# A change to a kernel

A Trainium2 kernel in raw Bass. Each change is traced through the code before it is run; then its result is given, and at the end why.

## The inputs

From the reference program:

~~~python
D_MODEL = 2048
BATCH = 1
SEQ = 256
DEPTH = 1
CTX_LEN = 256
GRID_W = 64
MIX_W = 2 * D_MODEL
SSD_W = MIX_W // 2
SSD_HEADS = 32
SSD_HEAD_DIM = SSD_W // SSD_HEADS
SSD_GROUPS = 8
SSD_STATE = 128
SSD_CHUNK = 128
CONV_W = 5
MLP_W = MIX_W - SSD_W
MLP_GROUPS = 16
MLP_GROUP_DIM = MLP_W // MLP_GROUPS
MLP_CHUNK = 128
GN = SSD_GROUPS * SSD_STATE
XBC_W = SSD_W + 2 * GN
DT_W = 2 * SSD_HEADS
IN_W = XBC_W + DT_W + SSD_W + 3 * MLP_W
EPS = 1e-6
DEPTH_2 = 2
N_EVEN = (DEPTH_2 + 1) // 2
N_ODD = DEPTH_2 // 2
A_HEAD_DIM = 64
A_HEADS = D_MODEL // 128
A_KV_HEADS = A_HEADS // 8
A_WIDTH = A_HEADS * A_HEAD_DIM
A_KV_WIDTH = A_KV_HEADS * A_HEAD_DIM
WINDOW = 128
A_BLOCK = 128
ROPE_THETA = 10000.0
B_HEAD_DIM = 128
B_HEADS = (D_MODEL // 2) // B_HEAD_DIM
B_WIDTH = B_HEADS * B_HEAD_DIM
B_CHUNK = 16
LB_FLOOR = 1e-30
C_HEAD_DIM = 128
C_HEADS = D_MODEL // C_HEAD_DIM
C_WIDTH = C_HEADS * C_HEAD_DIM
C_BLOCK = 128
EVEN_IN = sum(EVEN_SPLITS)
EVEN_MIX = A_WIDTH + B_WIDTH
def setup_inputs(seed=0):
    out = dict(first_inputs(seed))
    for name, value in second_inputs(seed + 1).items():
        if name != "x":
            out[name + "_2"] = value
    return out
def setup_inputs(seed=0):
    import zlib
    import numpy as np
    out = dict(_drawn_inputs(seed))
    spreads = {}
    factors = {'ctx': 4.622,
     'c_ctx': 4.426,
     'b_ada': 4.169,
     'g_post': 3.173,
     'conv_b': 8.0,
     'd_skip': 5.058,
     'g_ssd': 4.526,
     'g_v': 8.0,
     'b_s': 5.33,
     'g_mlp': 4.696,
     'ln_even_2': 4.652,
     'q_norm_a_2': 8.0,
     'k_norm_a_2': 8.0,
     'sinks_a_2': 7.825,
     'g_norm_b_2': 7.903,
     'ln_odd_2': 5.619}
    for name, (base, spread) in spreads.items():
        noise = np.random.default_rng([zlib.crc32(name.encode()), seed]).standard_normal(out[name].shape)
        drawn = base * np.exp(spread * noise) if base else spread * noise
        out[name] = __import__('jax').numpy.asarray(drawn.astype(out[name].dtype))
    for name, factor in factors.items():
        out[name] = (out[name] * factor).astype(out[name].dtype)
    return out
~~~

## The kernel

This version passes the check below. Parts that the changes do not touch are left out, as marked.

~~~python
import numpy as np
import concourse.bass as bass
from concourse import mybir
from contextlib import ExitStack
F32 = mybir.dt.float32
F32R = mybir.dt.float32r
ALU = mybir.AluOpType
ACT = mybir.ActivationFunctionType
AX = mybir.AxisListType
P = 128
D = 2048
KT = D // P
SEQ = 256
NT = SEQ // P
EPS = 1e-6
NCOL = 512
UPC = 8
GPC = 4
GRID_W, ROWS = 64, 4
SSD_W, HEADS, HD, GROUPS, STATE = 2048, 32, 64, 8, 128
RH = HEADS // GROUPS
GN = GROUPS * STATE
XBC_W = SSD_W + 2 * GN
# ... lines 24 to 44 left out
for _t, _rows in enumerate(VEC_TILES):
    _r = 0
# ... lines 47 to 58 left out
def constants():
# ... lines 60 to 65 left out
    parts = {
# ... lines 67 to 71 left out
    base = np.concatenate([np.asarray(parts[n]).astype(f) for n, _ in CONST], 1)
    lev = [(t == q)]
    for l in range(1, LEVELS + 1):
        s = 2 ** l
# ... lines 76 to 82 stand in the diff
    ("AK", 1, "tok", 256), ("AQ", 2, "tok", 512), ("BI", 2, "tok", 512), ("BG", 2, "tok", 512), ("AG", 2, "tok", 512),
    ("O2", 4, "tok", 512),
    ("CQ0", 1, "feat", 512), ("CK0", 1, "feat", 512), ("CV0", 1, "tok", 512),
# ... lines 86 to 103 stand in the diff
    return (q % 2) * D + (q // 2) * NCOL
PAIR0 = {"BQ0": 1, "BQ1": 1, "AQ": 1, "BI": 1, "BG": 1, "AG": 1, "O2": 1, "CQ0": 1, "CV0": 1, "CG": 1, "O3": 1}
def pair_of(ph, j):
    return (j + PAIR0.get(ph, 0)) % 2
# ... lines 108 to 115 stand in the diff
LEV0, LEV1 = 20, 38
HEAD_BEAT = 65
HGRN_BEAT = 74
TURN_BEAT = (94, 96, 98, 99, 101, 103, 105, 106)
_users = sorted([(HEAD_BEAT + 2 * h, "scores", h) for h in range(A_H)] + [(HGRN_BEAT + 2 * g, "hgrn", g) for g in range(4)]
                + [(b, "turn", x) for x, b in enumerate(TURN_BEAT)])
# ... lines 122 to 129 left out
def two_blocks_kernel(nc, ins, out):
    chunk0, c = {}, 0
    before, told = {}, {}
    uses, tells = [0] * 4, [0] * 4
    for name, n, mode, _ in PHASES:
        chunk0[name] = c
# ... lines 136 to 142 left out
    mode_of = {name: mode for name, _, mode, _ in PHASES}
    ncol_of = {name: ncol for name, _, _, ncol in PHASES}
# ... lines 145 to 153 left out
    def at(name, kb, shape, dt=F32):
        t = nc.alloc_sbuf_tensor_at(name, shape, dt, offset=base + int(kb * 1024))
        return t
    RAW = at("raw", 0, [P, 4, 2, NCOL])
    RAW6 = at("raw_first", 160, [P, 6, 2, NCOL])
    WHI = at("w_hi", 16, [P, 4, 2, NCOL], F32R)
    WLO = at("w_lo", 32, [P, 4, 2, NCOL], F32R)
    HHI = at("h_hi", 48, [P, 2, KT, SEQ], F32R)
    HLO = at("h_lo", 80, [P, 2, KT, SEQ], F32R)
# ... lines 163 to 181 left out
    ADR = at("ada_rows", 120, [P, 4, SEQ])
    SEA = at("pick_sum", 124, [P, 2, 2])
    SC = at("c_wide", 190, [P, KT, 32])
    VR = at("vec_rows", 184, [P, 4, P])
    HF = at("h_f", 186, [P, 2, 2 * SEQ])
    BT = at("bT", 112, [P, GROUPS, SEQ])
    CT = at("cT", 120, [P, GROUPS, SEQ])
# ... lines 189 to 194 stand in the diff
    XC = at("x_ctx", 184, [P, NT, 512])
    BG = at("b_grp", 188, [P, NT, 2, P])
    AW = at("dt_tmp", 120, [P, 4, 4, 64])
    A2 = at("dt_a_twice", 126, [P, NT, 2, 64])
    DTC = at("dt_cols", 124, [64, 2 * SEQ])
# ... lines 200 to 263 left out
    ACC = [nc.alloc_psum_tensor(f"acc{b}", [P, 512], F32) for b in range(4)]
    SB = [nc.alloc_psum_tensor(f"side{b}", [P, 512], F32) for b in range(4)]
    ctx = ExitStack()
    with ctx:
# ... lines 268 to 272 left out
        raw_in = [sem(f"raw_in{s}") for s in range(4)]
        ada_in, ada_used, hh_ok = [sem(f"ada_in{s}") for s in range(6)], sem("ada_used"), sem("hh_ok")
        hi_ready, lo_ready, unit_used = sem("hi_ready"), sem("lo_ready"), sem("unit_used")
        acc_done = [sem(f"acc_done{b}") for b in range(3)]
        acc_free = [sem(f"acc_free{b}") for b in range(4)]
        vec_turned, vec_ok, ada_done, ada_ok, mod_ok = sem("vec_turned"), sem("vec_ok"), sem("ada_done"), sem("ada_ok"), sem("mod_ok")
        ssq_ok, std_ok, xn_ok = sem("ssq_ok"), sem("std_ok"), sem("xn_ok")
        turned, h_ok = sem("turned"), sem("h_ok")
        act_seq, dve_seq, pool_step = sem("act_seq"), sem("dve_seq"), sem("pool_step")
        dtc_ok, dt_turned = sem("dtc_ok"), sem("dt_turned")
        z_ok, conv_ok, silu_ok, t_done, t_free = sem("z_ok"), sem("conv_ok"), sem("silu_ok"), sem("t_done"), sem("t_free")
# ... lines 284 to 308 left out
        qk_ok, cv_ok, n3_ok, z_done, ab_ok, spm_ok, sum_done, w3_ok, oc_done, oc_ok = (sem(n) for n in (
            "qk_ok", "cv_ok", "n3_ok", "z_done", "ab_ok", "spm_ok", "sum_done", "w3_ok", "oc_done", "oc_ok"))
# ... lines 311 to 317 stand in the diff
        block = ctx.enter_context(nc.Block())
        class Seq:
# ... lines 320 to 333 left out
        w_of = {
# ... lines 335 to 338 left out
        w_of = {n: w.rearrange("(t p) n -> p t n", p=P) for n, w in w_of.items()}
# ... lines 340 to 354 left out
        def split_steps(eng, one, ph, c, j, mid, evict, last=False, before_evict=3):
            n, nn = ncol_of[ph], next_ncol(ph, j)
            for u in range(3, UPC):
                one(c, u, n)
                if u in mid:
                    mid[u]()
            for u in range(before_evict):
                if not last:
                    one(c + 1, u, nn)
                if UPC + u in mid:
                    mid[UPC + u]()
            evict()
        @block.sync
        def _(sp):
            sp.dma_start(CON[:, 0:P], dram["const_a"][:, 0:P]).then_inc(con_in, 16)
            for pos, (kind, q, u) in enumerate(LOADS):
                if kind == "ada":
                    n = 8 * q + u
                    if n >= 6:
                        sp.wait_ge(ada_used, n - 5)
# ... lines 375 to 383 stand in the diff
            def load(ph, c, j, src, col, n, kt0=0, side=None):
                if not isinstance(c, int):
                    col = sp.snap(col)
                for u in range(UPC):
                    sp.wait_ge(lo_ready, c * UPC + u - 3)
                    k = (kt0 + 2 * u) % (w_of[src].shape[1])
                    sp.dma_start(RAW[:, u % 4, :, 0:n],
                                 w_of[src][:, k:k + 2, bass.ds(col, n)]).then_inc(raw_in[u % 4], 16)
                    if side is not None:
                        side(u)
            def run(ph, src, col, n=NCOL, count=None):
                cnt = count_of[ph] if count is None else count
                if cnt <= 2:
                    for j in range(cnt):
                        load(ph, chunk0[ph] + j, j, src, col + j * NCOL, n)
# ... lines 399 to 406 stand in the diff
            cV = chunk0["V"]
            load("V", cV, 0, "w_in", off + 2 * D, NCOL)
            sp.wait_ge(bg_ok, 4)
            sp.dma_start(WS[:], dram["w_s"][0].rearrange("g q k -> q g k")).then_inc(ws_in, 16)
            sp.wait_ge(st_done, 8)
            sp.dma_start(GV[:], dram["g_v"][0].partition_broadcast(P)).then_inc(gv_in, 16)
# ... lines 413 to 419 left out
            def gate_load(b):
                for n in range(32):
                    if GATE_BEAT[n] == b:
                        if n >= 3:
                            sp.wait_ge(gate_used, n - 2)
                        col = 2 * D + (n // 8) * NCOL
                        sp.dma_start(GS[:, n % 3], w_of["w_ada"][:, 2 * (n % 8):2 * (n % 8) + 2, col:col + NCOL]
                                     ).then_inc(gate_in[n % 3], 16)
            sp.wait_ge(h_turned, 8)
            for j in range(1, 8):
                if j == 2:
                    sp.dma_start(XR[:], dram["x"][0].rearrange("(t p) d -> p t d", p=P)).then_inc(xr_in, 16)
# ... lines 432 to 434 left out
            for name, at_, n in (("q_norm_a_2", 0, 64), ("k_norm_a_2", 64, 64), ("sinks_a_2", 128, 16)):
                sp.dma_start(NB[:, at_:at_ + n], dram[name][0].partition_broadcast(P)).then_inc(nb_in, 16)
            sp.dma_start(GNC[:], dram["g_norm_b_2"].rearrange("o p -> p o")).then_inc(nb_in, 16)
            sp.wait_ge(x_ok, 8)
            sp.dma_start(HM[:], dram["const_b"].rearrange("p (l q) -> p l q", l=8)).then_inc(hm_in, 16)
# ... lines 440 to 454 left out
            for j in range(4):
                sp.wait_ge(x_ok, 2 * j + 18)
                sp.dma_start(out[0].rearrange("(t p) d -> p t d", p=P)[:, :, j * NCOL:(j + 1) * NCOL],
                             X1[:, :, j * NCOL:(j + 1) * NCOL]).then_inc(stored, 16)
            sp.wait_ge(stored, 64)
        @block.tensor
# ... lines 461 to 481 stand in the diff
                        for kk in range(2):
                            kt = 2 * u + kk
                            w = (WHI[:, s, kk, b4 * P:(b4 + 1) * P], WLO[:, s, kk, b4 * P:(b4 + 1) * P])
                            h = (HHI[:, 0, kt, :], HLO[:, 0, kt, :])
                            for m, (l, r) in enumerate(passes(w, h)):
                                o = nc.tensor.matmul(ACC[b][:, (b4 % 2) * SEQ:(b4 % 2 + 1) * SEQ], l, r,
                                                     start=first and kk == 0 and m == 0 and b4 % 2 == 0,
# ... lines 489 to 502 stand in the diff
                        for kk in range(2):
                            kt = (2 * u + kk + turn) % KT
                            h = tuple(H[:, kt, t * P:(t + 1) * P] for H in left(kt0))
                            w = (WHI[:, s, kk, 0:n], WLO[:, s, kk, 0:n])
                            for m, (l, r) in enumerate(passes(h, w)):
# ... lines 508 to 516 left out
            def chunk(ph, c, j, i=0, hooks={}, kt0=0, first=True, last=True, pair=None, mode=None, turn=0, ahead={}):
                mode = mode_of[ph] if mode is None else mode
                pair = pair_of(ph, j) if pair is None else pair
                for u in range(UPC):
                    if u == 0 and first:
                        for b in banks_of(ph, mode_of[ph], j + 1 if mode == "tok2" else j):
                            n = before[ph, j][b]
                            if n or not isinstance(i, int):
                                pe.wait_ge(acc_free[b], i + n)
                    lastu = last and u == UPC - 1
                    if u in ahead:
                        ahead[u]()
                    done = unit(ph, c, u, pair, first and u == 0, lastu, kt0, mode, turn)
                    done[-1][1].then_inc(unit_used, 1)
                    if u in hooks:
                        hooks[u]()
            pe.wait_ge(con_in, 48)
            nc.tensor.transpose(SB[0][:, 0:32], VR[0:32, 0, :], con("ident", 32)[:, 0:32]).then_inc(vec_turned, 1)
            def turn_vec():
                pe.wait_ge(bc_in, 64)
                pe.wait_ge(vec_in, 16 * 12)
                pe.wait_ge(vec_ok, 1)
                for t, r in enumerate(VEC_ROWS):
                    o = nc.tensor.transpose(SB[0][:, t * P:t * P + r], VR[0:r, t, :], con("ident", r)[:, 0:r])
                o.then_inc(vec_turned, 1)
            pe.wait_ge(sc_ok, 3)
# ... lines 543 to 551 stand in the diff
                        o = nc.tensor.matmul(b[x:x + 32, 0:SEQ], SC[:, 2 * u + kk, :], RAW6[:, n % 6, kk, half * SEQ:(half + 1) * SEQ],
                                             start=u == 0, stop=u == UPC - 1, tile_position=(0, x))
# ... lines 554 to 565 stand in the diff
                if kt == 0:
                    pe.wait_ge(xn_ok, 4)
                if kt >= 4:
                    pe.wait_ge(xt_dve if kt % 2 else xt_act, kt // 2 - 1)
                for t in range(4):
# ... lines 571 to 598 stand in the diff
            def turn_x(n, cb):
                pe.wait_ge(silu_ok, n + 1)
                pe.wait_ge(t_free, n - 3)
                for t in range(4):
                    o = nc.tensor.transpose(SB[cb][:, t * P:(t + 1) * P], CV[:, cb, t * P:(t + 1) * P], con("ident"))
# ... lines 604 to 634 left out
            def turn_dt():
                pe.wait_ge(dtc_ok, 1)
                pe.wait_ge(mod_ok, 4)
# ... lines 638 to 644 stand in the diff
            chunk("B1", chunk0["B1"], 0, hooks=hk)
            X0, C0 = chunk0["X"], chunk0["C"]
            hk = {3 + cb: (lambda cb=cb: turn_ctx_b(1, cb)) for cb in range(4)}
            hk[7] = lambda: (pe.wait_ge(t_free, 8), cums())
            chunk("X", X0, 0, hooks=hk)
# ... lines 650 to 743 left out
            def gate_rows(b):
                pe.wait_ge(mod_ok, 5 + b)
# ... lines 746 to 904 left out
            chunk("O2", C2 + cc, 0, kt0=1, turn=8, hooks=beats2(cc),
                  ahead={u: (lambda u=u: pe.wait_ge(y2_lo, 2 * u + 2)) for u in range(UPC)})
# ... lines 907 to 966 left out
            chunk("O3", C3 + 16, 0, kt0=KT, hooks=beats3(16),
                  ahead={u: (lambda u=u: pe.wait_ge(y2_lo, 16 + u + 1)) for u in range(UPC)})
            for j in range(1, 4):
                chunk("O3", C3 + 16 + j, j, kt0=KT)
        @block.scalar
# ... lines 972 to 978 stand in the diff
            vec_load(act, VEC_TILES[:1], 0, "c", con_in)
            act.wait_ge(vec_turned, 1)
            act.activation(VT[:, 0, 0:32], SB[0][:, 0:32], ACT.Silu).then_inc(vec_ok, 1)
            act.wait_ge(vec_ok, 1)
            act.copy(SC[:, :, 0:2], VT[:, 0, 0:32].rearrange("p (s k) -> p k s", s=2)).then_inc(sc_ok, 1)
            def vec_out():
# ... lines 985 to 989 left out
                act.copy(VT[:, 3, 0:rest[3]], SB[0][:, 3 * P:3 * P + rest[3]]).then_inc(vec_ok, 1)
                act.copy(IDR[:], con("ident"))
                act.copy(NEGR[:], CON[:, CAT["neg_f"]:CAT["neg_f"] + 256].rearrange("p (a b) -> p a b", a=2))
            def xt_out(kt):
                act.wait_ge(turned, kt + 1)
                act.copy(XT[:, :, kt, :], ACC[kt % 4][:].rearrange("p (a t) -> p a t", a=2)).then_inc(xt_act, 1)
# ... lines 996 to 1003 left out
            def modulate(kt):
                act.wait_ge(xt_dve if kt % 2 else xt_act, kt // 2 + 1)
                act.wait_ge(mod_ok, kt // 4 + 1)
                if kt >= 2:
                    act.wait_ge(h_ok, kt - 1)
                for dst in (HF[:, kt % 2, :].rearrange("p (a t) -> p a t", a=2), HHI[:, :, kt, :]):
                    for a in range(2):
# ... lines 1011 to 1022 stand in the diff
                for b4 in range(4):
                    b = 2 * (j % 2) + b4 // 2
                    full(act, ph, j, b)
                    act.wait_ge(conv_ok, n + b4 - 3)
                    act.copy(ZB[:, b4, 0:SEQ], ACC[b][:, (b4 % 2) * SEQ:(b4 % 2 + 1) * SEQ]).then_inc(z_ok, 1)
                    if b4 % 2:
                        act.wait_ge(z_ok, n + b4 + 1)
                        act.sem_inc(acc_free[b], 1)
            def silu_b(k, cb):
# ... lines 1032 to 1034 left out
                act.activation(CV[:, cb, SEQ:], CV[:, cb, SEQ:], ACT.Silu).then_inc(silu_ok, 1)
            def silu_x(n, cb):
                act.wait_ge(conv_ok, n + 1)
                act.activation(CV[:, cb, :], CV[:, cb, :], ACT.Silu).then_inc(silu_ok, 1)
            def silu_c(k, cb):
# ... lines 1040 to 1043 left out
                act.activation(CT[:, 4 * k + cb, :], CV[:, cb, 0:SEQ], ACT.Silu).then_inc(silu_ok, 1)
# ... lines 1045 to 1050 left out
            def cum_out():
                act.wait_ge(cums_done, 1)
                s = SB[2][:, 0:128].rearrange("p (t h) -> p t h", t=NT)
                act.copy(ACS[:, 0], s).then_inc(cums_ok, 1)
# ... lines 1055 to 1057 left out
                for r0 in (0, 32, 64, 96):
                    d = r0 // 32 % 2
                    o = act.copy(ART[r0:r0 + 32, :], SB[3][r0:r0 + 32, d * 256:(d + 1) * 256])
                o.then_inc(cums_ok, 1)
            def states_out(k):
                act.wait_ge(st_done, k * 2 + 1)
                for d in range(2):
# ... lines 1065 to 1076 stand in the diff
            vec_out()
# ... lines 1078 to 1093 stand in the diff
            split_steps(act, hi, "X", X0, 0, mid, H(evict_wide, 8, X0, 0, "X", 0))
            split_steps(act, hi, "X", X0 + 1, 1, {3: cum_out, **{4 + cb: H(silu_x, 8 + cb, cb) for cb in range(4)}},
                        H(evict_wide, 12, X0 + 1, 0, "X", 1))
# ... lines 1097 to 1099 left out
                split_steps(act, hi, "X", i + (X0 + 2), 0, mid, H(evict_wide, i * 4 + 16, 0, i, "X", 2))
            mid = {4 + cb: H(silu_x, 20 + cb, cb) for cb in range(4)}
            mid[3] = H(states_out, 2)
            split_steps(act, hi, "C", C0, 0, mid, H(evict_feat, 24, "C", 0))
            mid = {4 + cb: H(silu_c, 0, cb) for cb in range(4)}
            mid[3] = H(states_out, 3)
            split_steps(act, hi, "C", C0 + 1, 1, mid, H(evict_feat, 28, "C", 1))
            def acc_wait(ph, j, b, i=0):
                full(act, ph, j, b, i, 2)
            def v_out(j):
                for t in range(NT):
# ... lines 1111 to 1116 left out
                    act.sem_inc(acc_free[b], 1)
# ... lines 1118 to 1127 left out
            def cb_out(g):
                act.wait_ge(cb_done, g + 1)
                act.copy(CBS[:], SB[2][:].rearrange("p (k q) -> p k q", k=NT)).then_inc(cbs_ok, 1)
# ... lines 1131 to 1141 left out
            def gate_out(ph, j, i=0, n=0):
                for t in range(NT):
# ... lines 1144 to 1147 left out
                    act.activation(SG[:, t], ACC[b][:], ACT.Silu).then_inc(gate_ok, 1)
                    act.wait_ge(gate_ok, k + 1)
                    act.sem_inc(acc_free[b], 1)
# ... lines 1151 to 1165 left out
            def squares(src, ok, n_ok, col, done_, n_prev=0):
                act.wait_ge(ok, n_ok)
                for t in range(NT):
                    for q in range(4):
                        if n_prev + 4 * t + q:
                            act.wait_ge(done_, n_prev + 4 * t + q)
                        act.activation(DUMP[:], src[:, t, q * NCOL:(q + 1) * NCOL], ACT.Square,
                                       accum_out=STAT[:, col + 4 * t + q:col + 4 * t + q + 1]).then_inc(done_, 1)
# ... lines 1174 to 1176 left out
            def gate_row_out(b):
                act.wait_ge(gg_done, b + 1)
                act.copy(GG[:, b * NCOL:(b + 1) * NCOL], SB[b][:]).then_inc(gg_ok, 1)
# ... lines 1180 to 1256 left out
            def bf_out(hb):
# ... lines 1258 to 1260 left out
                for y in range(2):
                    b = 2 * pair_of(ph, 0) + y
                    acc_wait(ph, 0, b)
                    half = lambda T_: T_[:, hb, 2 * y:2 * y + 2, :].rearrange("p h t -> p (h t)")
# ... lines 1265 to 1267 left out
                    act.sem_inc(acc_free[b], 1)
# ... lines 1269 to 1276 left out
            def bq_out(hb):
                ph = f"BQ{hb}"
                for y in range(2):
# ... lines 1280 to 1287 left out
                    act.sem_inc(acc_free[b], 1)
# ... lines 1289 to 1299 left out
            def att_wide(hb):
                n = hb * 9 + 8
                act.wait_ge(at_done, n + 1)
                act.copy(AT8[:, hb], SB[2 * (n % 2)][:].rearrange("p (h q) -> p h q", h=4)).then_inc(aw_ok, 1)
            def ak_out():
                for t in range(NT):
# ... lines 1306 to 1308 left out
                    act.copy(AV[:, t, :], ACC[b][:, 128:256]).then_inc(aq_ok, 1)
                    act.wait_ge(aq_ok, t + 1)
                    act.sem_inc(acc_free[b], 1)
            def tok_out(ph, j, dst, s, n):
                for t in range(NT):
                    b = 2 * pair_of(ph, j) + t
                    acc_wait(ph, j, b)
                    act.copy(dst[:, t, j * NCOL:(j + 1) * NCOL], ACC[b][:]).then_inc(s, 1)
                    act.wait_ge(s, n + t + 1)
                    act.sem_inc(acc_free[b], 1)
# ... lines 1319 to 1324 left out
            def qt_out(n):
                act.wait_ge(aq_turned, n + 1)
                dst = KTT[:] if n == 0 else QT[:, 2 * n - 2:2 * n, :]
                act.copy(dst, SB[n % 4][0:64, :].rearrange("p (h t) -> p h t", h=2)).then_inc(qt_ok, 1)
# ... lines 1329 to 1334 left out
            def pt_out(h):
# ... lines 1336 to 1338 left out
                act.copy(PT[:, h % 2], SB[2 + h % 2][:, 0:384].rearrange("p (k q) -> p k q", k=3)).then_inc(pt_ok, 1)
# ... lines 1340 to 1348 left out
            def gate2(ph, j, n):
                for t in range(NT):
# ... lines 1351 to 1354 left out
                    act.activation(SG2[:, t], ACC[b][:], ACT.Silu).then_inc(gate_ok, 1)
                    act.wait_ge(gate_ok, n + t + 17)
                    act.sem_inc(acc_free[b], 1)
# ... lines 1358 to 1420 left out
            def quad_out(q, x):
# ... lines 1422 to 1424 left out
                for y in range(2):
# ... lines 1426 to 1434 left out
                    act.sem_inc(acc_free[b], 1)
# ... lines 1436 to 1448 left out
            def gate3(j):
                for t in range(NT):
# ... lines 1451 to 1454 left out
                    act.activation(SG3[:, t], ACC[b][:], ACT.Silu).then_inc(gate_ok, 1)
                    act.wait_ge(gate_ok, 2 * j + t + 25)
                    act.sem_inc(acc_free[b], 1)
            def y3_high(x):
                act.wait_ge(y2_turned, 8 + x + 1)
                act.copy(GHI[:, 2 * x:2 * x + 2, :].rearrange("p k t -> p (k t)"),
                         SB[2 + SIDE3_USER["turn", x] % 2][:]).then_inc(y2_hi, 1)
# ... lines 1462 to 1481 left out
            for j in range(4):
                split_steps(act, hi, "O3", C3 + 16 + j, j, {u: (lambda u=u: side3(8 * (16 + j) + u)) for u in range(3, 11)},
                            nothing, last=j == 3)
        @block.vector
        def _(dve):
            seq = Seq(dve, dve_seq)
            def lo(c, u, n):
                dve.wait_ge(hi_ready, c * UPC + (u + 1))
                dve.tensor_tensor(WLO[:, u % 4, :, 0:n], RAW[:, u % 4, :, 0:n],
                                  WHI[:, u % 4, :, 0:n].bitcast(F32), ALU.subtract).then_inc(lo_ready, 1)
            dve.sem_inc(gate_free, 2)
# ... lines 1493 to 1495 left out
            dve.tensor_tensor(SEA[:], pick[:, 0, :, 0:2], pick[:, 1, :, 0:2], ALU.add).then_inc(sc_ok, 1)
            def ada_out(q):
# ... lines 1498 to 1509 stand in the diff
                seq(o)
                k = slice(4 * r, 4 * r + 4)
                for s in range(2):
                    dve.tensor_copy(MOD[:, 2 + s, k], ADAV[:, k, s])
                    o = dve.scalar_tensor_tensor(MOD[:, s, k], ADAV[:, 16 + 4 * r:20 + 4 * r, s], 1.0,
                                                 vec("g_pre", 4 * r, 4), ALU.add, ALU.mult)
                o.then_inc(mod_ok, 1)
            def xt_out(kt):
                dve.wait_ge(turned, kt + 1)
                dve.tensor_copy(XT[:, :, kt, :], ACC[kt % 4][:].rearrange("p (a t) -> p a t", a=2)).then_inc(xt_dve, 1)
# ... lines 1520 to 1535 left out
            def gate_col_out(q):
# ... lines 1537 to 1540 left out
                dve.tensor_tensor(MOD[:, 4, s_], MOD[:, 5, s_], vec("g_post", 4 * q, 4), ALU.mult).then_inc(mod_ok, 1)
# ... lines 1542 to 1567 left out
                                  ALU.mult).then_inc(xn_ok, 1)
            def halve(kt):
# ... lines 1570 to 1595 stand in the diff
                    pass
# ... lines 1597 to 1603 stand in the diff
                steps = []
                for k in (0, 1, 3, 4):
# ... lines 1606 to 1652 left out
            def cum_in():
# ... lines 1654 to 1657 left out
                                      ART[r0:r0 + 32, :].bitcast(F32), ALU.subtract)
                dve.tensor_tensor(WCX[:], WCX[:], DTV[:, 2:4], ALU.mult).then_inc(cums_ok, 1)
# ... lines 1660 to 1672 stand in the diff
            for cb in range(4):
                f = H(b_out, 4 + cb, cb)
                mid[5 + cb] = both(mid[5 + cb], f) if 5 + cb in mid else f
            split_steps(dve, lo, "X", X0, 0, mid, lambda: None)
# ... lines 1677 to 1685 left out
            split_steps(dve, lo, "X", X0 + 1, 1, mid, lambda: None)
# ... lines 1687 to 1690 left out
                split_steps(dve, lo, "X", i + (X0 + 2), 0, mid, lambda: None)
# ... lines 1692 to 1694 left out
            split_steps(dve, lo, "C", C0, 0, mid, lambda: None)
            nothing = lambda: None
            split_steps(dve, lo, "C", C0 + 1, 1, {3 + cb: H(conv, 24 + cb, 24 + cb, cb, False) for cb in range(4)}, nothing)
# ... lines 1698 to 1714 left out
            def u_out(j, i=0):
                for t in range(NT):
# ... lines 1717 to 1723 left out
                    dve.sem_inc(acc_free[b], 1)
# ... lines 1725 to 1754 left out
            def gated(dst, ph, j, n, s):
# ... lines 1756 to 1761 left out
                if s is not None:
                    dve.wait_ge(gate_free, n + 4)
                    dve.sem_inc(s, 2)
# ... lines 1765 to 1821 left out
            def o_part(r):
                for t in range(NT):
# ... lines 1824 to 1827 left out
                    if r < 3:
                        dve.tensor_copy(O[:, t, s], ACC[b][:]).then_inc(o_ok, 1)
                    else:
                        dve.wait_ge(gg_ok, 4)
                        dve.tensor_tensor(O[:, t, s], ACC[b][:], GG[:, s], ALU.mult).then_inc(o_ok, 1)
                    dve.wait_ge(o_ok, 2 * r + t + 1)
                    dve.sem_inc(acc_free[b], 1)
# ... lines 1835 to 2084 left out
                dve.tensor_tensor(flat(GLO), SB[2 + SIDE3_USER["turn", x] % 2][:], flat(GHI).bitcast(F32),
                                  ALU.subtract).then_inc(y2_lo, 1)
# ... lines 2087 to 2181 left out
~~~

## The check

Each version is built for the chip and then run in the instruction-level simulator with its race detector on. The run must end, and the outputs must be finite and agree with the reference within bounds. A version can fail by a data race, a semaphore race, a deadlock, NaN or inf, wrong values, a read of memory that it has not written, or a refusal by the build. The simulator fills memory that was never written with NaN and refuses most reads of bytes that still belong to an earlier tile.

## Change 1, to the kernel above

~~~diff
--- before.py
+++ after.py
@@ -76,7 +76,7 @@
         lev.append((t // s == q // s) & (t % s < s // 2) & (q % s >= s // 2))
     return base, np.stack(lev, 1).astype(f).reshape(P, 8 * P)
 PHASES = [
-    ("B0", 1, "wide", 512), ("DT", 1, "dt", 64), ("B1", 1, "wide", 512), ("X", 4, "wide", 512), ("C", 2, "feat", 512),
+    ("B0", 1, "wide", 512), ("BD", 1, "pair", 320), ("B1", 1, "half", 256), ("X", 4, "wide", 512), ("C", 2, "feat", 512),
     ("V", 4, "tok", 512), ("U", 4, "tok", 512), ("M", 4, "tok", 512), ("S", 4, "tok", 512),
     ("O1", 8, "tok2", 512),
     ("BF0", 1, "feat", 512), ("BQ0", 1, "feat", 512), ("BF1", 1, "feat", 512), ("BQ1", 1, "feat", 512),
@@ -86,18 +86,18 @@
     ("CR", 9, "quad", 512), ("CG", 4, "tok", 512), ("O3", 4, "tok", 512),
 ]
 PREFIX = [("ada", q, u) for q in range(2) for u in range(UPC)]
-for _r in range(3):
-    _next = [("ada", q, u) for q in (2 * _r + 2, 2 * _r + 3) for u in range(UPC)]
-    _b = [("B0", 0, 2 * _r), ("B0", 0, 2 * _r + 1)]
-    PREFIX += _next[:12] + _b[:1] + (_next[12:15] + _b[1:] + _next[15:] if _r < 2 else _next[12:] + _b[1:])
-PREFIX += [("B0", 0, 6), ("B0", 0, 7)]
-B0_AT = [PREFIX.index(("B0", 0, u)) for u in range(UPC)]
+PREFIX += [("turn", 0, kt) for kt in range(8)] + [("cols", 0, 0)] + [("turn", 0, kt) for kt in range(8, KT)]
+for _r in range(1, 4):
+    _next = [("ada", q, u) for q in (2 * _r, 2 * _r + 1) for u in range(UPC)]
+    _m = [("w", 0, 4 * _r - 4 + x) for x in range(4)]
+    PREFIX += _next[:7] + _m[:1] + _next[7:12] + _m[1:2] + _next[12:]
+    PREFIX += _m[2:3] + [("cols", _r, 0)] + _m[3:] if _r < 3 else [("cols", _r, 0)] + _m[2:]
+PREFIX += [("w", 0, m) for m in range(12, 16)]
 LOADS = [x for x in PREFIX if x[0] == "ada"]
-for _u in range(UPC):
-    LOADS.insert(B0_AT[_u] - 8, ("B0", 0, _u))
-ADA_END = [PREFIX.index(("ada", q, UPC - 1)) for q in range(8)]
-ADA_TURN_AT = [ADA_END[2 * r + 1] + 2 for r in range(3)] + [ADA_END[7]]
-TURN_AT = [14 + kt // 2 for kt in range(KT)]
+for _m in range(16):
+    _at = len([x for x in PREFIX[:PREFIX.index(("w", 0, _m))] if x[0] in ("ada", "w")])
+    LOADS.insert(_at - 6, ("w", 0, _m))
+VEC_AT = 10
 GATE_BEAT = [11 + 3 * n // 2 for n in range(32)]
 GSUM_BEAT = [GATE_BEAT[8 * q + 7] for q in range(4)]
 def ada_col(q):
@@ -108,8 +108,10 @@
 def banks_of(ph, mode, j):
     if mode == "wide":
         return [0, 1, 2, 3]
-    if mode == "dt":
-        return [0]
+    if mode == "half":
+        return [0, 1]
+    if mode == "pair":
+        return []
     if mode == "tok2":
         return [] if j % 2 == 0 else [2 * (j // 2 % 2), 2 * (j // 2 % 2) + 1]
     return [2 * pair_of(ph, j), 2 * pair_of(ph, j) + 1]
@@ -189,6 +191,7 @@
     XW = at("x_w", 120, [P, 2, NT, 512])
     XH = at("x_h", 128, [P, NT, SSD_W])
     ST = at("states", 144, [P, 2, SSD_W])
+    ZB2 = at("z_more", 144, [P, 2, 512])
     BK = at("b_ctx", 160, [P, NT, GN])
     ZB = at("z_blk", 168, [P, 4, 512])
     CV = at("conv", 176, [P, 4, 512])
@@ -311,7 +314,7 @@
         stored = sem("stored")
         def full(eng, ph, j, b, i=0, step=1):
             if b == banks_of(ph, mode_of[ph], j)[-1]:
-                last = (chunk0[ph] + j + 1) * UPC
+                last = 2 * UPC - 1 if ph == "B0" else (chunk0[ph] + j + 1) * UPC
                 eng.wait_ge(unit_used, last if isinstance(i, int) and i == 0 else i * (step * UPC) + last)
             else:
                 eng.wait_ge(acc_done[b], told[ph, j][b] + 1 + i)
@@ -375,9 +378,14 @@
                     sp.dma_start(RAW6[:, n % 6], w_of["w_ada"][:, 2 * u:2 * u + 2, ada_col(q):ada_col(q) + NCOL]
                                  ).then_inc(ada_in[n % 6], 16)
                 else:
+                    k = u // 2 * 2
                     if u >= 4:
                         sp.wait_ge(lo_ready, u - 3)
-                    sp.dma_start(RAW[:, u % 4], w_of["w_in"][:, 2 * u:2 * u + 2, SSD_W:SSD_W + NCOL]).then_inc(raw_in[u % 4], 16)
+                    if u % 2:
+                        for o, col, n in ((0, SSD_W + NCOL, 256), (256, XBC_W, 64)):
+                            sp.dma_start(RAW[:, u % 4, :, o:o + n], w_of["w_in"][:, k:k + 2, col:col + n]).then_inc(raw_in[u % 4], 16)
+                    else:
+                        sp.dma_start(RAW[:, u % 4], w_of["w_in"][:, k:k + 2, SSD_W:SSD_W + NCOL]).then_inc(raw_in[u % 4], 16)
                 if pos in (3, 5):
                     sp.dma_start(XIN[:, (pos - 3) // 2], dram[("x", "ctx")[(pos - 3) // 2]][0].rearrange("(t p) d -> p t d", p=P)
                                  ).then_inc(x_in, 16)
@@ -399,8 +407,7 @@
                 else:
                     with sp.Fori(0, cnt) as j:
                         load(ph, j + chunk0[ph], j, src, j * NCOL + col, n)
-            run("DT", "w_in", XBC_W, 64)
-            run("B1", "w_in", SSD_W + NCOL)
+            run("B1", "w_in", SSD_W + NCOL + 256, 256)
             run("X", "w_in", 0)
             run("C", "w_in", SSD_W + GN)
             off = XBC_W + DT_W
@@ -461,21 +468,30 @@
         def _(pe):
             def passes(l, r):
                 return ((l[0], r[0]), (l[0], r[1]), (l[1], r[0]))
-            def unit(ph, c, u, pair, first, last, kt0=0, mode=None, turn=0):
+            def unit(ph, c, u, pair, first, last, kt0=0, mode=None, turn=0, m=None):
                 mode, n = mode_of[ph] if mode is None else mode, ncol_of.get(ph, NCOL)
-                pe.wait_ge(lo_ready, c * UPC + u + 1)
-                s = u % 4
+                pe.wait_ge(lo_ready, (c * UPC + u if m is None else m) + 1)
+                s = (u if m is None else m) % 4
                 done = []
-                if mode == "wide":
-                    for b in range(4):
+                if mode in ("wide", "half", "pair"):
+                    bank = SB[1:3] if mode == "pair" else ACC
+                    for b in range(4 if mode == "wide" else 2):
                         for kk in range(2):
                             kt = 2 * u + kk
                             w = (WHI[:, s, kk, b * P:(b + 1) * P], WLO[:, s, kk, b * P:(b + 1) * P])
                             h = (HHI[:, :, kt, :], HLO[:, :, kt, :])
-                            for m, (l, r) in enumerate(passes(w, h)):
-                                o = nc.tensor.matmul(ACC[b][:].rearrange("p (a t) -> p a t", a=2), l, r,
-                                                     start=first and kk == 0 and m == 0, stop=last and kk == 1 and m == 2)
+                            for x, (l, r) in enumerate(passes(w, h)):
+                                o = nc.tensor.matmul(bank[b][:].rearrange("p (a t) -> p a t", a=2), l, r,
+                                                     start=first and kk == 0 and x == 0, stop=last and kk == 1 and x == 2)
                         done.append((b, o))
+                    if mode == "pair":
+                        for kk in range(2):
+                            kt = 2 * u + kk
+                            w = (WHI[:, s, kk, 256:320], WLO[:, s, kk, 256:320])
+                            for x, (l, r) in enumerate(passes(w, (HHI[:, :, kt, :], HLO[:, :, kt, :]))):
+                                o = nc.tensor.matmul(SB[0][0:64, :].rearrange("p (a t) -> p a t", a=2), l, r,
+                                                     start=first and kk == 0 and x == 0, stop=last and kk == 1 and x == 2)
+                        done = [(0, o)]
                 elif mode == "feat":
                     for b4 in range(4):
                         b = 2 * pair + b4 // 2
@@ -489,14 +505,6 @@
                                                      stop=last and kk == 1 and m == 2, skip_group_check=True)
                         if b4 % 2:
                             done.append((b, o))
-                elif mode == "dt":
-                    for kk in range(2):
-                        kt = 2 * u + kk
-                        w = (WHI[:, s, kk, 0:n], WLO[:, s, kk, 0:n])
-                        for m, (l, r) in enumerate(passes(w, (HHI[:, :, kt, :], HLO[:, :, kt, :]))):
-                            o = nc.tensor.matmul(ACC[0][0:n, :].rearrange("p (a t) -> p a t", a=2), l, r,
-                                                 start=first and kk == 0 and m == 0, stop=last and kk == 1 and m == 2)
-                    done.append((0, o))
                 else:
                     for t in range(NT):
                         b = 2 * pair + t
@@ -543,9 +551,11 @@
             def ada(q, u):
                 n = 8 * q + u
                 pe.wait_ge(ada_in[n % 6], (n // 6 + 1) * 16)
-                if u == 0 and q >= 2:
-                    pe.wait_ge(ada_ok, q - 1)
-                b = SB[1 + q % 2]
+                if u == 0 and q:
+                    pe.wait_ge(ada_ok, q)
+                    if q % 2 == 0:
+                        pe.wait_ge(mod_ok, q // 2)
+                b = SB[3]
                 for kk in range(2):
                     for half in range(2):
                         x = 32 * (2 * kk + half)
@@ -554,12 +564,10 @@
                 o.then_inc(ada_used, 1)
             def ada_turn(r):
                 pe.wait_ge(ada_ok, 2 * r + 2)
-                if r:
-                    pe.wait_ge(mod_ok, r)
                 for q in (2 * r, 2 * r + 1):
                     for k in range(2):
                         b = ada_col(q) // P + k
-                        o = nc.tensor.matmul(SB[3][:, 0:64].rearrange("p (b s) -> p b s", s=2)[:, b:b + 3:2, :],
+                        o = nc.tensor.matmul(SB[3][:, 256:320].rearrange("p (b s) -> p b s", s=2)[:, b:b + 3:2, :],
                                              ADR[:, q % 4, k * P:(k + 1) * P], SEA[:], start=True, stop=True)
                 o.then_inc(ada_done, 1)
             def turn(kt):
@@ -571,28 +579,33 @@
                     o = nc.tensor.transpose(ACC[kt % 4][:, t * P:(t + 1) * P],
                                             XIN[:, t // 2, t % 2, kt * P:(kt + 1) * P], con("ident"))
                 o.then_inc(turned, 1)
-            for pos, (kind, q, u) in enumerate(PREFIX):
+            for pos, (kind, r, u) in enumerate(PREFIX):
                 if kind == "ada":
-                    ada(q, u)
+                    ada(r, u)
+                elif kind == "turn":
+                    turn(u)
+                elif kind == "cols":
+                    ada_turn(r)
                 else:
                     if u == 0:
                         pe.wait_ge(xt_act, KT // 2)
                         pe.wait_ge(xt_dve, KT // 2)
-                    pe.wait_ge(h_ok, 2 * u + 2)
-                    done = unit("B0", 0, u, 0, u == 0, u == UPC - 1)
+                    if u == 1:
+                        pe.wait_ge(vec_ok, 2)
+                    pe.wait_ge(h_ok, u // 2 * 2 + 2)
+                    done = unit("BD" if u % 2 else "B0", 0, u // 2, 0, u < 2, u >= 14, m=u)
                     done[-1][1].then_inc(unit_used, 1)
-                if pos == 10:
+                if pos == VEC_AT:
                     turn_vec()
-                if pos in ADA_TURN_AT:
-                    ada_turn(ADA_TURN_AT.index(pos))
-                for kt in range(KT):
-                    if pos == TURN_AT[kt]:
-                        turn(kt)
             def turn_ctx_b(k, cb):
                 n = 4 * k + cb
                 pe.wait_ge(silu_ok, n + 1)
                 if n >= 4:
                     pe.wait_ge(t_free, n - 3)
+                elif cb == 0:
+                    pe.wait_ge(dtc_ok, 1)
+                elif cb < 3:
+                    pe.wait_ge(z_ok, 4 + cb)
                 for t in range(NT):
                     o = nc.tensor.transpose(SB[cb][:, t * P:(t + 1) * P], CV[:, cb, SEQ + t * P:SEQ + (t + 1) * P], con("ident"))
                 o.then_inc(t_done, 1)
@@ -638,7 +651,6 @@
                 for t in range(4):
                     o = nc.tensor.transpose(SB[3][:, t * 64:(t + 1) * 64], DTC[:, t * P:(t + 1) * P], con("ident", 64)[:, 0:64])
                 o.then_inc(dt_turned, 1)
-            chunk("DT", chunk0["DT"], 0)
             hk = {3 + cb: (lambda cb=cb: turn_ctx_b(0, cb)) for cb in range(3)}
             hk[1] = turn_dt
             hk[6] = lambda: (pe.wait_ge(dtr_ok, 1), turn_ctx_b(0, 3))
@@ -972,7 +984,7 @@
         def _(act):
             seq = Seq(act, act_seq)
             def hi(c, u, n):
-                act.wait_ge(raw_in[u % 4], (c * 2 + (u // 4 + 1)) * 16)
+                act.wait_ge(raw_in[u % 4], (c * 2 + (u // 4 + 1)) * 16 + (u % 2) * 64)
                 if not (isinstance(c, int) and c * UPC + u < 4):
                     act.wait_ge(unit_used, c * UPC + (u - 3))
                 act.copy(WHI[:, u % 4, :, 0:n], RAW[:, u % 4, :, 0:n]).then_inc(hi_ready, 1)
@@ -1011,12 +1023,17 @@
                         o = act.activation(dst[:, a], XT[:, a, kt, :], ACT.Identity, scale=MOD[:, a, kt:kt + 1],
                                            bias=MOD[:, 2 + a, kt:kt + 1])
                 o.then_inc(hh_ok, 1)
+            def evict_pair():
+                act.wait_ge(unit_used, 2 * UPC)
+                for b in range(2):
+                    act.copy(ZB2[:, b, :], SB[1 + b][:]).then_inc(z_ok, 1)
+                act.copy(DTC[:], SB[0][0:64, :]).then_inc(dtc_ok, 1)
             def evict_wide(n, c, i=0, ph="B0", j=0):
-                for b in range(4):
+                for b in banks_of(ph, mode_of[ph], j):
                     full(act, ph, j, b, i)
                     if not (isinstance(n, int) and n == 0):
                         act.wait_ge(conv_ok, n + b - 3)
-                    act.copy(ZB[:, b, :], ACC[b][:]).then_inc(z_ok, 1)
+                    act.copy(ZB[:, b + 2 if ph == "B1" else b, :], ACC[b][:]).then_inc(z_ok, 1)
                     act.wait_ge(z_ok, n + b + 1)
                     act.sem_inc(acc_free[b], 1)
             def evict_feat(n, ph, j):
@@ -1065,12 +1082,13 @@
                     act.wait_ge(st_done, k * 2 + d + 1)
                     act.copy(ST[:, d, bass.ds(k * 512, 512)], SB[d][:]).then_inc(st_free, 1)
             H = lambda f, *a: (lambda: f(*a))
-            def dt_evict():
-                full(act, "DT", 0, 0)
-                act.copy(DTC[:], ACC[0][0:64, :]).then_inc(dtc_ok, 1)
-                act.wait_ge(dtc_ok, 1)
-                act.sem_inc(acc_free[0], 1)
-            c1 = chunk0["DT"]
+            def first_hi(m):
+                act.wait_ge(raw_in[m % 4], (m // 4 + 1) * (32 if m % 2 else 16))
+                if m >= 4:
+                    act.wait_ge(unit_used, m - 3)
+                n = 320 if m % 2 else NCOL
+                act.copy(WHI[:, m % 4, :, 0:n], RAW[:, m % 4, :, 0:n]).then_inc(hi_ready, 1)
+            c1 = chunk0["B1"]
             for t in range(4):
                 squares_in(t)
             root_in()
@@ -1078,16 +1096,17 @@
             for kt in range(0, KT, 2):
                 xt_out(kt)
             for r in range(4):
-                hi(0, 2 * r, NCOL)
-                hi(0, 2 * r + 1, NCOL)
-                for kt in range(4 * r, 4 * r + 4):
-                    modulate(kt)
+                for x in (0, 2):
+                    modulate(4 * r + x)
+                    modulate(4 * r + x + 1)
+                    first_hi(4 * r + x)
+                    first_hi(4 * r + x + 1)
+            evict_wide(0, 0)
+            evict_pair()
             for u in range(3):
-                hi(c1, u, ncol_of["DT"])
-            evict_wide(0, 0)
-            split_steps(act, hi, "DT", c1, 0, {}, dt_evict)
-            split_steps(act, hi, "B1", c1 + 1, 0, {4 + cb: H(silu_b, 0, cb) for cb in range(4)},
-                        H(evict_wide, 4, c1 + 1, 0, "B1", 0))
+                hi(c1, u, ncol_of["B1"])
+            split_steps(act, hi, "B1", c1, 0, {4 + cb: H(silu_b, 0, cb) for cb in range(4)},
+                        H(evict_wide, 6, c1, 0, "B1", 0))
             X0, C0 = chunk0["X"], chunk0["C"]
             mid = {4 + cb: H(silu_b, 1, cb) for cb in range(4)}
             mid[3] = dt_exp
@@ -1498,12 +1517,12 @@
                 dve.wait_ge(ada_used, 8 * q + 8)
                 if q >= 4:
                     dve.wait_ge(ada_done, q // 2 - 1)
-                dve.tensor_copy(ADR[:, q % 4, :], SB[1 + q % 2][:, 0:SEQ]).then_inc(ada_ok, 1)
+                dve.tensor_copy(ADR[:, q % 4, :], SB[3][:, 0:SEQ]).then_inc(ada_ok, 1)
             def mod(r):
                 dve.wait_ge(ada_done, r + 1)
                 if r == 0:
                     dve.wait_ge(vec_ok, 2)
-                parts = SB[3][:, 0:64].rearrange("p (b s) -> p b s", s=2)
+                parts = SB[3][:, 256:320].rearrange("p (b s) -> p b s", s=2)
                 for b in (4 * r, 16 + 4 * r):
                     o = dve.tensor_tensor(ADAV[:, b:b + 4], parts[:, b:b + 4],
                                           VT[:, 1, b:b + 4].unsqueeze(2).to_broadcast([P, 4, 2]), ALU.add)
@@ -1570,26 +1589,35 @@
                 dve.wait_ge(hh_ok, kt + 1)
                 f = HF[:, kt % 2, :].rearrange("p (a t) -> p a t", a=2)
                 dve.tensor_tensor(HLO[:, :, kt, :], f, HHI[:, :, kt, :].bitcast(F32), ALU.subtract).then_inc(h_ok, 1)
-            c1 = chunk0["DT"]
             mean_in()
             for t in range(4):
                 norm_in(t)
-            for kt in range(1, KT, 2):
+            ada_out(0)
+            ada_out(1)
+            for kt in range(1, 8, 2):
                 xt_out(kt)
-                if kt == 1:
-                    ada_out(0)
-                    ada_out(1)
+            mod(0)
+            for kt in range(9, KT, 2):
+                xt_out(kt)
+            def first_lo(m):
+                lo(m // UPC, m % UPC, 320 if m % 2 else NCOL)
             for r in range(4):
-                if r:
-                    ada_out(2 * r)
-                    ada_out(2 * r + 1)
-                lo(0, 2 * r, NCOL)
-                lo(0, 2 * r + 1, NCOL)
-                mod(r)
-                for kt in range(4 * r, 4 * r + 4):
-                    halve(kt)
+                halve(4 * r)
+                halve(4 * r + 1)
+                first_lo(4 * r)
+                if r < 3:
+                    ada_out(2 * r + 2)
+                first_lo(4 * r + 1)
+                halve(4 * r + 2)
+                halve(4 * r + 3)
+                first_lo(4 * r + 2)
+                if r < 3:
+                    ada_out(2 * r + 3)
+                    mod(r + 1)
+                first_lo(4 * r + 3)
+            c1 = chunk0["B1"]
             for u in range(3):
-                lo(c1, u, ncol_of["DT"])
+                lo(c1, u, ncol_of["B1"])
             def conv(n, blk, cb, ctx=True):
                 dve.wait_ge(z_ok, n + 1)
                 if isinstance(n, int) and n < 4:
@@ -1597,7 +1625,7 @@
                 else:
                     dve.wait_ge(t_done, n - 3) if not (isinstance(n, int) and n >= 24) else None
                 w = lambda k: (VT[:, 2, bass.ds(blk + 32 * k, 1)] if k < 4 else VT[:, 3, bass.ds(blk, 1)])
-                z, v = ZB[:, cb, :], CV[:, cb, :]
+                z, v = ZB2[:, cb, :] if isinstance(n, int) and n in (4, 5) else ZB[:, cb, :], CV[:, cb, :]
                 end = 512 if ctx else SEQ
                 seq(dve.tensor_scalar(v[:, 0:end], z[:, 0:end], w(2), VT[:, 1, bass.ds(blk + 48, 1)], ALU.mult, ALU.add))
                 xr = lambda a: a[:, 0:SEQ].rearrange("p (r w) -> p r w", w=GRID_W)
@@ -1660,13 +1688,12 @@
                 dve.wait_ge(cums_ok, 6)
             H = lambda f, *a: (lambda: f(*a))
             both = lambda *fs: (lambda: [f() for f in fs])
-            split_steps(dve, lo, "DT", c1, 0, {}, lambda: None)
             mid = {3 + cb: H(conv, cb, 16 + cb, cb) for cb in range(4)}
             mid[3] = both(dt_bias, mid[3])
             for cb in range(4):
                 f = H(b_out, cb, cb)
                 mid[5 + cb] = both(mid[5 + cb], f) if 5 + cb in mid else f
-            split_steps(dve, lo, "B1", c1 + 1, 0, mid, lambda: None)
+            split_steps(dve, lo, "B1", c1, 0, mid, lambda: None)
             X0, C0 = chunk0["X"], chunk0["C"]
             mid = {3 + cb: H(conv, 4 + cb, 20 + cb, cb) for cb in range(4)}
             mid[4] = both(mid[4], dt_soft)
~~~

### Trace

1. The hunks, in order.
 - PHASES: "DT" becomes "BD" (pair, 320 columns), and "B1" becomes half, 256 columns.
 - PREFIX and LOADS: rebuilt around 16 "w" units. `banks_of` gains half and pair.
 - ZB2: 4 KiB at 144, inside ST.
 - `full`: "B0" ends at `unit_used` 15.
 - SP: odd units issue two DMAs. The "DT" run goes and the B1 columns move.
 - PE: `unit` gains `m`. Pair mode uses SB[0..2], and ada uses only SB[3], with its turns at columns 256:320.
 - PE prefix loop and `turn_ctx_b` waits change.
 - ACT: `raw_in` formula, `evict_pair`, `evict_wide`, `first_hi`, order.
 - DVE: SB[3] reads, order of `ada_out`/`mod`/`halve`/`first_lo`, and the conv source.

2. Chunk counts. B0, BD and B1 are chunks 0, 1, 2. The 16 units give `lo_ready` 16 = 2*8, so B1 starts at the right value. Even slots of `raw_in` receive 4*16 = 64 and odd slots 4*32 = 128. `(c*2 + ...)*16 + (u%2)*64` at c=2 gives 80 for slot 0 and 144 for slot 1. Both fit. `first_hi` waits for the full 32 per odd unit, so two DMAs on one semaphore are both covered.

3. Is SB[3] safe for ada accumulation beside the turn? A `start=True` turn clears written-bits across the whole bank, as the Trainium skill's PSUM page says. Every "cols" entry stands after all 16 ada units of its round, so no ada group is open. Ada q=2 waits `ada_ok` 2 and `mod_ok` 1, and odd q waits `ada_ok` q. The reads of ADR source columns and of 256:320 are therefore ordered before PE writes again.

4. SB[0] for dt: unit m=1 waits `vec_ok` 2, the increment on the last printed copy of `vec_out`. Later, `turn_ctx_b` cb=0 waits `dtc_ok` 1, cb=1 waits `z_ok` 5 and cb=2 waits `z_ok` 6. These match `evict_pair`'s reads of SB[0], SB[1] and SB[2]. SB[3] is reached by `turn_dt` after `mod_ok` 4. Closed.

5. Conv sources: `z_ok` reaches 4, then 6 from `evict_pair`, then 8 from B1. B1 writes ZB[2] after `conv_ok` 3 and ZB[3] after `conv_ok` 4, so conv 2 and conv 3 have finished with them. Conv 4 and 5 read ZB2, written at `z_ok` 5 and 6. ST is filled only after X-phase convs, which follow conv 5 on DVE. What else lies at 144 is left out.

6. The first round of the prefix. PE runs ada 0..15, turns 0..7, cols 0, turns 8..15. DVE runs `ada_out(0)`, `ada_out(1)`, `xt_out` 1,3,5,7, `mod(0)`, then 9 onward. `turn(9)` needs `xt_dve` 3, and 4 exist. `turn(13)` needs 5, which `xt_out(9)` gives. `mod(0)` needs cols 0, issued after turn 7. No cycle.

7. LOADS positions. Counting only ada and w entries, PREFIX holds m0 at 23, m1 29, m2 34, m3 35, m4 43, m5 49, m6 54, m7 55, m8 63, m9 69, m10 74, m11 75, m12..m15 at 76..79. With `LOADS.insert(_at - 6, ...)` they land at 17, 23, 28, 29, 37, 43, 48, 49, 57, 63, 68, 69, 70, 71, 72, 73. Insertions ascend, so these are final positions.

8. Can an SP wait `lo_ready >= u - 3` block an ada load that the same lo needs? A middle trip, m5 at 43: before it stand 38 ada loads, n up to 37, whose gate is `ada_used` 32. PE reaches ada 31 once m0 and m1 have run. m1's lo follows `ada_out(2)`, which needs `ada_used` 24. Available. m5 itself waits `lo_ready` 2, met.

9. m7 at 49 waits `lo_ready` 4. Lo 3 follows `ada_out(3)` (`ada_used` 32) and `mod(1)`, with 42 ada loads issued. Met. m11 at 69 waits `lo_ready` 8. Lo 7 follows `ada_out(5)` (`ada_used` 48), with 58 loads ahead. Met.

10. The last trips. m12 at 70 waits 9: lo 8 needs `mod(2)` and ada up to 47. Met. m13 at 71 waits 10: lo 9 follows `ada_out(6)`, `ada_used` 56, and loads through n=57 are issued. Met. m14 at 72 waits 11: lo 10 comes before `ada_out(7)`. Met, given `unit_used` 7 for its hi.

11. m15 at 73: `sp.wait_ge(lo_ready, u - 3)` is 12. Ahead of it are 73 entries, 15 of them w, so 58 ada loads, n=0..57. The loads n=58..63 stand behind it on SP's in-order stream. The twelfth increment is `first_lo(11)`. At r=2 DVE runs lo 8, `ada_out(6)`, lo 9, lo 10, `ada_out(7)`, `mod(3)`, lo 11. `ada_out(7)` begins with `dve.wait_ge(ada_used, 8 * q + 8)`, which is 64.

12. Could `ada_used` reach 64 otherwise? PE's ada(7, 2) is n=58 and waits `ada_in[4] >= (58 // 6 + 1) * 16 = 160`. That is the tenth load on slot 4 (4, 10, ..., 58), which SP has not issued. So `ada_used` stops at 58 at most. Could another `lo_ready` increment arrive? Only `lo` raises it, and `first_lo(0..10)` gives exactly 11 before `ada_out(7)`.

13. The cycle is SP at m15 (`lo_ready` 12), DVE at `ada_out(7)` (`ada_used` 64), PE at n=58 (`ada_in`), and SP's unissued load. It depends on no timing. The placement of cols 3 before m10 does not help, since PE cannot reach it.

14. Weighing: bank sharing, slot counts and conv buffers close on printed waits. The load order of m15 against `ada_out(7)` does not, and it is certain on every schedule. The forecast is a hang in the prefix, before any output.

Verdict before the run: it deadlocks (chance of passing: 4 in 100).

### Result

The version deadlocked.

~~~text
DeadlockException: Deadlock detected!
simulate(): machine quiescent with 38 timeline(s) still parked — deadlock:
  Core 0: DVE waits for PE, PE waits for SP, SP waits for DVE.
  The program has branches, so an instruction said to be still to come may never run.
  Core 0: DVE is stuck at I-16601 (EventSemaphore, just before kernel.py:1520): ada_used (Sem123) is 58 and must be >= 64. PE I-2196 (Matmult, kernel.py:562) would add 1, 
~~~

## Trying a fix

Steps 11 to 13 found it: DVE's `ada_used` 58 against 64 is `ada_out(7)`; PE I-2196 is the ada matmul lacking load 58, queued behind m15. The message is cut after "would add 1,". Only m15 must follow the last ada load; its `lo_ready` guard must stay.

~~~diff
--- before.py
+++ after.py
@@ -97,5 +97,5 @@
 for _m in range(16):
     _at = len([x for x in PREFIX[:PREFIX.index(("w", 0, _m))] if x[0] in ("ada", "w")])
-    LOADS.insert(_at - 6, ("w", 0, _m))
+    LOADS.insert(_at - 6 if _m < 15 else _at, ("w", 0, _m))
 VEC_AT = 10
 GATE_BEAT = [11 + 3 * n // 2 for n in range(32)]
~~~

For m15 `_at` is 79, the length of LOADS then, so loads 58 to 63 precede it. They wait for `ada_used` 53 to 58, which PE reaches through m8 and m9. Then `ada_out(7)`, cols 3, `mod(3)` and lo 11 follow, and m15 passes. Slot counts stay unchanged. The risk is a fault hidden behind the hang, above all what left-out lines place at 144 KiB or count for the new modes. Chance of passing: 77 in 100.

The patched version passed the check.

The run confirms that the order no longer deadlocks in the simulator and that no second fault shows there; the patched version was not run on a chip. The patch cures the fault and gives up only the six-place lead of m15's load. One phrase of the forecast is too strong: "through m8 and m9". The count 58 needs n = 57, which stands before m9 in `PREFIX`; m9 is needed only for counts from 61 on, such as the 64 of `ada_out(7)`.

## Why change 1 failed

The deciding rule comes from the code: one queue issues in order, so a load whose slot wait depends on a later load of the same queue never goes out. The kernel above also hoisted its loads, but its last B0 unit, u = 7, needed only lo 3, which DVE runs before the last `ada_out`. The Trainium skill's page on debugging hangs names an unsatisfiable set of semaphore waits as a cause of hangs, so a chip would be expected to hang too (not run).

The trace in hindsight. Steps 11 to 13 decided it, and their counts hold, as do the positions in step 7.

Step 4 is false where it says "the increment on the last printed copy of `vec_out`". The increment sits on `act.copy(VT[:, 3, 0:rest[3]], ...)`, and the copies to `IDR` and `NEGR` are printed after it. Neither reads SB[0], so the closure stands.

Step 5 left the other users of offset 144 open because those lines are left out. The deadlock does not settle that. The patched version keeps ZB2 there and passes, which settles it for the simulator only. Step 14 is too strong where it says that the conv buffers close on printed waits, because what else uses the bytes of ZB2 is not printed.

To carry over. When loads are interleaved on one issuing queue, take each load that waits for a slot, count the other loads ahead of it, and check that the increment its slot wait needs does not itself depend on a load queued behind it.
